# A change to a kernel

A Trainium2 kernel in Tile for eight cores. Each change is traced through the code before it is run; then its result is given, and at the end why.

## The inputs

From the reference program:

~~~python
D_MODEL = 1024
BATCH = 1
SEQ = 1024
DEPTH = 1
D_MIX = D_MODEL
DIFF_WIDTH = D_MIX // 2
DIFF_HEADS = 4
DIFF_QK_DIM = 64
DIFF_V_DIM = DIFF_WIDTH // DIFF_HEADS
NSA_WIDTH = D_MIX - DIFF_WIDTH
NSA_HEADS = 8
NSA_HEAD_DIM = NSA_WIDTH // NSA_HEADS
NSA_KV_HEADS = 2
NSA_GROUP = NSA_HEADS // NSA_KV_HEADS
CMP_BLOCK = 32
CMP_STRIDE = 16
CMP_HIDDEN = 256
SEL_BLOCK = 64
SEL_TOPK = 8
N_LOCAL_BLOCKS = 2
FORCE_BONUS = 1000.0
WINDOW = 512
Q_BLOCK = 128
SEL_Q_BLOCK = 32
RMS_EPS = 1e-6
NEG_BIG = -1e30
COL_DIFF_Q = DIFF_HEADS * 2 * DIFF_QK_DIM
COL_DIFF_K = DIFF_HEADS * 2 * DIFF_QK_DIM
COL_DIFF_V = DIFF_WIDTH
COL_DIFF_Z = DIFF_WIDTH
COL_NSA_Q = NSA_WIDTH
COL_NSA_KV = 6 * NSA_KV_HEADS * NSA_HEAD_DIM
COL_NSA_Z = NSA_WIDTH
COL_NSA_GATE = 3 * NSA_HEADS
IN_COLS = COL_DIFF_Q + COL_DIFF_K + COL_DIFF_V + COL_DIFF_Z + COL_NSA_Q + COL_NSA_KV + COL_NSA_Z + COL_NSA_GATE
kernel_name = 'hymba_diffattn_nsa_block'
_drawn_inputs = setup_float32
def setup_float32(seed: int = 0) -> dict:
    key = jax.random.key(0)
    ks = jax.random.split(key, 20)
    f32 = jnp.float32
    nrm = lambda k, shape, s: jax.random.normal(k, shape, f32) * s
    return {
        'x': nrm(ks[0], (BATCH, SEQ, D_MODEL), 1.0),
        'norm_g': 1.0 + nrm(ks[1], (DEPTH, D_MODEL), 0.02),
        'w_in': nrm(ks[2], (DEPTH, D_MODEL, IN_COLS), D_MODEL ** -0.5),
        'diff_q_norm_g': 1.0 + nrm(ks[3], (DEPTH, DIFF_QK_DIM), 0.02),
        'diff_k_norm_g': 1.0 + nrm(ks[4], (DEPTH, DIFF_QK_DIM), 0.02),
        'diff_lambda_q1': nrm(ks[5], (DEPTH, DIFF_QK_DIM), 0.1),
        'diff_lambda_k1': nrm(ks[6], (DEPTH, DIFF_QK_DIM), 0.1),
        'diff_lambda_q2': nrm(ks[7], (DEPTH, DIFF_QK_DIM), 0.1),
        'diff_lambda_k2': nrm(ks[8], (DEPTH, DIFF_QK_DIM), 0.1),
        'diff_subln_g': 1.0 + nrm(ks[9], (DEPTH, DIFF_V_DIM), 0.02),
        'nsa_q_norm_g': 1.0 + nrm(ks[10], (DEPTH, NSA_HEAD_DIM), 0.02),
        'nsa_k_norm_g': 1.0 + nrm(ks[11], (DEPTH, 3, NSA_HEAD_DIM), 0.02),
        'cmp_pos': nrm(ks[12], (DEPTH, 2, CMP_BLOCK, NSA_HEAD_DIM), 0.1),
        'cmp_w1': nrm(ks[13], (DEPTH, 2, CMP_BLOCK * NSA_HEAD_DIM, CMP_HIDDEN), (CMP_BLOCK * NSA_HEAD_DIM) ** -0.5),
        'cmp_b1': nrm(ks[14], (DEPTH, 2, CMP_HIDDEN), 0.01),
        'cmp_w2': nrm(ks[15], (DEPTH, 2, CMP_HIDDEN, NSA_HEAD_DIM), CMP_HIDDEN ** -0.5),
        'w_out': nrm(ks[16], (DEPTH, D_MIX, D_MODEL), D_MIX ** -0.5),
    }
def setup_float32(seed=0):
    import zlib
    import numpy as np
    out = dict(_drawn_inputs(seed))
    spreads = {}
    factors = {'norm_g': 3.926,
     'diff_q_norm_g': 7.458,
     'diff_k_norm_g': 8.0,
     'diff_lambda_q1': 200.0,
     'diff_lambda_q2': 2.972,
     'diff_lambda_k2': 4.558,
     'diff_subln_g': 23.568,
     'nsa_q_norm_g': 8.0,
     'nsa_k_norm_g': 8.0,
     'cmp_pos': 5.695,
     'cmp_b1': 36.641}
    for name, (base, spread) in spreads.items():
        noise = np.random.default_rng([zlib.crc32(name.encode()), seed]).standard_normal(out[name].shape)
        drawn = base * np.exp(spread * noise) if base else spread * noise
        out[name] = __import__('jax').numpy.asarray(drawn.astype(out[name].dtype))
    for name, factor in factors.items():
        out[name] = (out[name] * factor).astype(out[name].dtype)
    return out
def setup_inputs():
    return {k: jnp.asarray(v).astype(jnp.bfloat16) for k, v in setup_float32(0).items()}
~~~

## The kernel

This version passes the check below. Parts that the changes do not touch are left out, as marked.

~~~python
import collections
import functools
import itertools
from contextlib import ExitStack
import numpy as np
import concourse.bass as bass
import concourse.tile as tile
from concourse import mybir
from concourse.kernels.custom_comms.operand import DstId, remote_transfer
from concourse.libnrt import PhysicalAddress, logical_to_physical_core_id
from concourse.replica_groups import get_dma_mask_from_physical
F16, BF16, F32 = mybir.dt.float16, mybir.dt.bfloat16, mybir.dt.float32
ACT = mybir.ActivationFunctionType
OP = mybir.AluOpType
AX = mybir.AxisListType
EPS = 1e-6
BIG = 32768.0
KA = 128
C_DQ, C_DK, C_DV, C_KSW, C_KCV, C_VSW, C_NQ, C_NZ, C_NG, C_DZ, C_END = (
    0, 256, 512, 768, 896, 1024, 1152, 1408, 1664, 1688, 1944)
T_ID, T_BIG, T_BD, T_C4, T_W4, T_CMP, T_END = 0, 128, 256, 384, 512, 640, 1144
M_W, M_C, M_D, M_END = 0, 128, 640, 1152
NEG = -1e30
def input_shard_spec():
    return {}
def _rows(b0, b1):
    while b0 < b1:
        n = min(b1 - b0, {0: 4, 1: 1, 2: 2, 3: 1}[b0 % 4])
        yield b0, b0 + n
        b0 += n
def _peer(arm, r):
    phys = logical_to_physical_core_id(arm.logical - arm.logical % 8 + r, arm.node_id_4)
    return PhysicalAddress.from_phys(phys, node_id=arm.node_id_4)
def _tables():
# ... lines 35 to 45 left out
    for j in range(4):
# ... lines 47 to 50 left out
        s16[j, :, T_C4:T_C4 + 128] = np.tile(neg(posn[:, None] <= qpos[None, :]), (1, 4))
        s16[j, :, T_W4:T_W4 + 128] = np.tile(neg(posn[:, None] > qpos[None, :]), (1, 4))
        late = np.where(posn[None, :] <= qpos[:, None], 0.0, NEG)
        msk[j, :, M_W:M_W + 128] = np.tile(np.where(posn[None, :] > qpos[:, None], 0.0, NEG), (4, 1))
        msk[j, :, M_C + 384:M_C + 512] = np.tile(late, (4, 1))
# ... lines 56 to 61 left out
        f32[j, :, 0:32] = np.tile(np.eye(32), (4, 1))
# ... lines 63 to 72 left out
        f32[j, :, 112] = np.tile(qpos >= 31, 4)
# ... lines 74 to 83 left out
def kernel(tc, ins, outs):
# ... lines 85 to 94 left out
    MM = nc.tensor.matmul
    nc.scalar.preload_act_table_set("natural_log_exp_and_others")
    groups = [list(range(8))]
    with tc.sbuf_pool(name="cst", bufs=1) as cst, tc.sbuf_pool(name="wk", bufs=2) as wk, \
            ExitStack() as stk:
        ps = None
        def T(shape, dt, name):
            return cst.tile(shape, dt, name=name)
        def one_ps(dt=F32, name="one"):
            return ps.tile([128, 512 if dt == F32 else 1024], dt, name=name, tag="one")
        def sm_ps(dt=F32, name="sm"):
            return ps.tile([128, 512 if dt == F32 else 1024], dt, name=name, tag="one")
        def acc_ps(name="acc"):
            return ps.tile([128, 512], F32, name=name, tag="acc", bufs=3)
# ... lines 109 to 112 left out
        wt = cst.tile([128, 8, C_END], BF16, name="wt", tag="w")
# ... lines 114 to 122 left out
        for Th in range(2):
# ... lines 124 to 129 left out
        ld(pr2[5:9, :], ins["cmp_b1"][0].rearrange("v (h p) -> (v h) p", p=128))
        def wload(dst, n, off):
            sp(wt[:, :, dst:dst + n], w_in[:, :, bass.ds(off, n)])
        g64 = gg * 64
# ... lines 134 to 150 left out
        qS, qW = T([128, 8, 4, 32], F16, "qS"), T([128, 8, 4, 32], F16, "qW")
        qD = T([128, 4, 8, 32], F16, "qD")
        fl = lambda ap: ap.rearrange("p b h i -> p (b h i)")
        kSf, kWf = fl(kS[:]), fl(kW[:])
# ... lines 155 to 158 left out
        def late_loads(q):
# ... lines 160 to 174 left out
            for k, n in enumerate(("diff_lambda_q1", "diff_lambda_k1", "diff_lambda_q2", "diff_lambda_k2")):
                q(lamv[:, k, :], ins[n][0:1, :].to_broadcast([128, 64]))
        epsb = T([128, 2], F32, "epsb")
        nc.vector.memset(epsb[:, 0:1], 64 * EPS)
# ... lines 179 to 182 left out
        hs = T([128, 4, 64], F16, "hs")
        nc.gpsimd.memset(hs[:, :, 63:64], 0.0)
        e2v = T([128, 2, 2, 65], F16, "e2v")
        e3v = T([128, 2, 2, 129], F16, "e3v")
        nc.vector.memset(e2v[:, :, :, 64:65], 1.0)
        nc.vector.memset(e3v[:, :, :, 128:129], 1.0)
        nc.vector.memset(kDf[96:128, 0:2], 1.0)
        nc.gpsimd.memset(kWf[96:128, :], 1.0)
        nc.gpsimd.memset(fl(qW[96:128]), 0.0)
        nc.gpsimd.memset(kDf[96:128, 2], 1.0)
        nc.gpsimd.memset(kDf[96:128, 3], 1.0)
        nc.gpsimd.memset(qDf[96:128], 0.0)
        nc.gpsimd.memset(fl(qS[96:128]), 0.0)
        nc.gpsimd.memset(kSf[96:128, :], 1.0)
        EN = mybir.EngineType
        STT = nc.vector.scalar_tensor_tensor
        TT = nc.vector.tensor_tensor
# ... lines 200 to 203 left out
        vD = T([128, 4, 2, 2, 129], F16, "vD")
        recv = {n: T([128, w], F16, n) for n, w in (("r0", 512), ("rD1", 256), ("rN1", 256))}
        everys = [T([128, 8, 512], BF16, f"every{k}") for k in range(2)]
        cc = stk.enter_context(tc.collective(
            replica_groups=groups, sems=8,
            shared_outs=[t[:] for t in (land1, land2, land3, vSW, vD, *recv.values(), *everys)]))
        sems = iter(cc.sems)
        ps = stk.enter_context(tc.psum_pool(name="ps", bufs=5))
        man = tc.manual_schedule(engines={EN.PE, EN.Activation, EN.DVE})
# ... lines 213 to 220 left out
        def xsq(b, dve=False):
            sq = wk.tile([128, 1024], F16, name="sq")
            if dve:
                nc.vector.tensor_tensor_reduce(sq[:], xb[:, b, :], xb[:, b, :], 1.0, 0.0, OP.mult, OP.add, ssq[:, b:b + 1])
            else:
                nc.scalar.activation(sq[:], xb[:, b, :], ACT.Square, accum_out=ssq[:, b:b + 1])
            nc.scalar.activation(rx[:, b:b + 1], ssq[:, b:b + 1], ACT.Ln, bias=epsb[:, 1:2], scale=1.0 / 1024)
            nc.scalar.activation(rx[:, b:b + 1], rx[:, b:b + 1], ACT.Exp, scale=-0.5)
        def xtp(b):
            xs = wk.tile([128, 1024], F16, name="xs")
            nc.vector.tensor_scalar(xs[:], xb[:, b, :], rx[:, b:b + 1], None, OP.mult)
            tp = tps[b] = one_ps(F16, "tp")
            for dt in range(8):
                nc.tensor.transpose(tp[:, dt * 128:dt * 128 + 128], xs[:, dt * 128:dt * 128 + 128], ident)
        def xev(b):
            TT(xT[:, :, b, :], tps[b][:].rearrange("p (t q) -> p t q", t=8),
               gvf[:, 8:16].unsqueeze(2).to_broadcast([128, 8, 128]), OP.mult)
        own = lambda dt: xT[:, dt].rearrange("p b q -> p (b q)")
        def proj(c0, n, rhs, pt=None, k0=0):
            pt = pt or (acc_ps() if c0 != C_KCV else one_ps())
            for k in range(k0, n // 256):
                for dt in range(8):
                    MM(pt[:, 256 * k:256 * k + 256], wt[:, dt, c0 + 128 * k:c0 + 128 * k + 128], rhs(dt), start=dt == 0, stop=dt == 7)
            return pt[:, :n]
        def vproj(c0, n):
            pt = one_ps()
            for t in range(2):
                for dt in range(8):
                    MM(pt[:, n * t:n * t + n], xT[:, dt, t, :], wt[:, dt, c0:c0 + n], start=dt == 0, stop=dt == 7)
            return pt[:, :2 * n]
        def square(pt, n):
            q2 = wk.tile([128, 512], BF16, name="q2")
            nc.scalar.activation(q2[:, :n], pt, ACT.Square)
            return q2
        def rstd(q2, n):
            s_ = one_ps(name="sp")
            MM(s_[:, :n], bd64, q2[:, :n], start=True, stop=True)
            rs = wk.tile([128, 512], F32, name="rs")
            nc.scalar.activation(rs[:, :n], s_[:, :n], ACT.Ln, bias=epsb[:, 0:1])
            nc.scalar.activation(rs[:, :n], rs[:, :n], ACT.Exp, scale=-0.5)
            return rs
        def sigmoid(e, eng=nc.vector):
            eng.tensor_scalar(e, e, 1e18, 1.0, OP.min, OP.add)
            nc.scalar.activation(e, e, ACT.Ln)
            nc.scalar.activation(e, e, ACT.Exp, scale=-1.0)
        def group_gather(land, mine, vland=None, vmine=None):
            sem = next(sems)
            for arm in tc.SwitchCoreId([EN.Pool], n=256):
                me = arm.logical % 8
                sends, vsends = [], []
                for k in range(4):
# ... lines 272 to 274 left out
                    to = [DstId(rid=pa.rid, pnc=pa.pnc)]
                    sends.append(remote_transfer(dst_ids=to, dma_engine_mask=sum(1 << e for e in engines),
                                                 remote_sem=sem.sem, src=mine, dst=land[:, me % 4, :]))
                    for b, e in enumerate(engines if vland is not None else ()):
                        r = 32 * (me % 4)
                        vsends.append(remote_transfer(
# ... lines 281 to 284 left out
                if vsends:
                    cc.remote_dma_fused(vsends)
            if vland is None:
                cc.wait_inc(sem, 16, acquire=[land[:]])
            else:
                cc.wait_inc(sem, 32, acquire=[land[:], vland[:]])
        def gather_first(land, mine):
            sem = next(sems)
            for arm in tc.SwitchCoreId([EN.Pool], n=256):
                me = arm.logical % 8
                total = sum(bin(get_dma_mask_from_physical(_peer(arm, k).phys, _peer(arm, 0).phys)).count("1")
                            for k in range(8))
                pa = _peer(arm, 0)
# ... lines 298 to 306 left out
        def warm_up(n):
            for _ in range(n):
                MM(warm[:, 0:384], ident, c16[:, 0:384], start=True, stop=True)
# ... lines 310 to 316 left out
        xev(0)
        TT(xT[:, 4:8, 1, :], tps[1][:, 512:1024].rearrange("p (t q) -> p t q", t=4),
           gvf[:, 12:16].unsqueeze(2).to_broadcast([128, 4, 128]), OP.mult)
        for dt in range(4):
            nc.scalar.activation(xT[:, dt, 1, :], tps[1][:, 128 * dt:128 * dt + 128], ACT.Copy, scale=gvf[:, 8 + dt:9 + dt])
        kvA, kvB = T([128, 256], F16, "kvA"), T([128, 256], F16, "kvB")
        warm_up(6)
        pt = proj(C_KCV, 256, own)
        for k, dst in enumerate((kvA, kvB)):
            TT(dst[:].rearrange("p (m s) -> p m s", s=4), pt.rearrange("p (m s) -> p m s", s=4),
               gvf[:, 4 * k:4 * k + 4].unsqueeze(1).to_broadcast([128, 64, 4]), OP.add)
        pk = proj(C_KSW, 256, own)
        q2k = square(pk, 256)
        hp_ = [one_ps(name="hps%d" % kv) for kv in range(2)]
        for ht in range(2):
            for s in range(8):
                src = kvA if s < 4 else kvB
                for kv in range(2):
                    sl = slice(64 * kv, 64 * kv + 64)
# ... lines 336 to 345 left out
        nc.vector.tensor_copy(gv2[:, 0:9], prp[:, 0:9])
        nc.vector.tensor_scalar(gk[:], gv2[:, 1:5], 8.0, None, OP.mult)
        e2k = T([128, 256], F16, "e2k")
        rsk = rstd(q2k, 256)
        STT(e2k[:], pk, gk[:, 2:3], rsk[:, :256], OP.mult, OP.mult)
        nc.vector.memset(c16[0:1, T_C4:T_C4 + 2], 0.0)
        nc.scalar.copy(e2v[:, :, :, 0:64], pv.rearrange("p (t h d) -> p t h d", t=2, h=2))
# ... lines 353 to 358 left out
        rsd = rstd(q2d, 512)
        STT(e3k[:], pdk, gk[:, 0:1], rsd[:], OP.mult, OP.mult)
        nc.scalar.copy(e3v[:, :, :, 0:128], pdv.rearrange("p (t h d) -> p t h d", t=2, h=2))
        group_gather(land3, e3k[:], vD, e3v)
# ... lines 363 to 367 left out
        u = T([128, 2, 256], F32, "u")
        TT(u[:, 0, :].rearrange("p (k m) -> p k m", k=4), hq[:, 0:256].rearrange("p (k m) -> p k m", k=4),
           gv2[:, 5:9].unsqueeze(2).to_broadcast([128, 4, 64]), OP.add)
        nc.scalar.activation(u[:, 1, :], u[:, 0, :], ACT.Exp, scale=-1.0)
        pdq_ = acc_ps()
        proj(C_DQ, 256, own, pdq_)
# ... lines 374 to 377 left out
        hT = T([128, 2, 2, 64], F16, "hT")
        TT(hT[:].rearrange("p a b m -> p (a b m)"), u[:, 0, :], u[:, 1, :], OP.mult)
        nc.vector.tensor_copy(kW[0:64], l2(slice(64, 128)))
        for h in range(4):
            sl, c0 = slice(64 * (h % 2), 64 * (h % 2) + 64), 256 * (h // 2)
            v = lambda a: a.rearrange("p (b i) -> p b i", i=32)
            STT(qS[0:64, :, h, :], v(pnq[sl, c0:c0 + 256]), gv2[sl, 2:3], v(rsn[sl, c0:c0 + 256]), OP.mult, OP.mult)
        q2q = square(pdq, 512)
        nc.vector.tensor_copy(qW[0:64], qS[0:64])
        later = collections.deque()
        zD = T([128, 2, 256], F32, "zD")
        zN = T([128, 2, 256], F32, "zN")
        gN = T([128, 2, 3, 4], F32, "gN")
        zst = {}
        def zproj(key, c0, n, t):
            pt = one_ps(name="zps")
            for dt in range(8):
                MM(pt[:, :n], xT[:, dt, t, :], wt[:, dt, c0:c0 + n], start=dt == 0, stop=dt == 7)
            th = wk.tile([128, 280], F32, name="th", bufs=4)
            zc = wk.tile([128, 256], F32, name="zc", bufs=4)
            nc.scalar.activation(th[:, :n], pt[:, :n], ACT.Exp, scale=-1.0)
            nc.scalar.copy(zc[:], pt[:, 0:256])
            zst[key] = zc, th
        def clamp(key):
            e = zst[key][1][:, :280 if key[0] == "n" else 256]
            nc.vector.tensor_scalar(e, e, 1e18, 1.0, OP.min, OP.add)
        def zsig(key):
            e = zst[key][1][:, :280 if key[0] == "n" else 256]
            nc.scalar.activation(e, e, ACT.Ln)
            nc.scalar.activation(e, e, ACT.Exp, scale=-1.0)
        def zfin_n(Th):
            zc, th = zst["n", Th]
            nc.gpsimd.tensor_tensor(zN[:, Th, :], th[:, 0:256], zc[:], OP.mult)
            nc.gpsimd.tensor_copy(gN[:, Th].unsqueeze(2),
                                  th[:, 256:280].rearrange("p (c g h) -> p c g h", c=3, g=2)[:, :, bass.ds(gg, 1), :])
        def zfin_d(Th):
            zc, th = zst["d", Th]
            zd = zD[:, Th, :].rearrange("p (h d) -> p h d", h=2)
            nc.gpsimd.tensor_tensor(zD[:, Th, :], th[:, 0:256], zc[:], OP.mult)
            nc.gpsimd.tensor_tensor(zd, zd, sgf[:].unsqueeze(1).to_broadcast([128, 2, 128]), OP.mult)
        def row_max(dst, lq, kf, tiles):
            for k, (o, e, m) in enumerate(tiles):
                n = 128 * (e - o)
                S = one_ps(name="S")
                MM(S[:, 0:n], lq, kf[0:KA, 128 * o:128 * e], start=True, stop=True)
                d = dst[:, k:k + 1]
                if m is None:
                    nc.vector.tensor_reduce(d, S[:, 0:n], AX.X, OP.max)
                else:
                    scr = wk.tile([128, 512], BF16, name="scr")
                    nc.vector.tensor_tensor_reduce(scr[:, 0:n], S[:, 0:n], cm16[:, m:m + n], 1.0, -3e38, OP.add, OP.max, d)
                yield 0.53 * n, 1.05 * n + 70
        nms = {n: T([128, 8, 2], F16, "nm" + n) for n in "wsd"}
        def max_row(name, Th, put):
            nm = nms[name][:, 4 * Th:4 * Th + 4]
            if Th:
                TT(nm[:, :, 0:1], nm[:, :, 0:1], nm[:, :, 1:2], OP.max)
            yield
            mr = one_ps(name="mr")
            for k in range(4):
                MM(mr[96:97, 128 * k:128 * k + 128], nm[:, k, 0:1], ident, start=True, stop=True)
            yield
            put(mr[96:97, :])
            yield
        def nsa_max(kf, qt, win, name, Th):
            for b in range(4 * Th, 4 * Th + 4):
                if b < 4:
                    tiles = [(0, b + 1, M_C + 384 - 128 * b)]
                elif win:
                    tiles = [(b - 4, b, M_W), (b, b + 1, M_C + 384)]
                else:
                    tiles = [(0, 4, None), (4, b + 1, M_C + 384 - 128 * (b - 4))]
                yield from row_max(nms[name][:, b], qt[0:KA, b].rearrange("p h i -> p (h i)"), kf, tiles)
            yield from max_row(name, Th, lambda r: nc.scalar.mul(
                qt[96:97, 4 * Th:4 * Th + 4].rearrange("p b h i -> p (b h i)"), r, -1.0))
        def diff_max(Th):
            for c in range(4):
                yield from row_max(nms["d"][:, 4 * Th + c], qDf[0:KA, c, 128 * Th:128 * Th + 128], kDf[:, c],
                                   [(0, 4, None), (4, 8, M_D)] if Th else [(0, 4, M_D)])
            yield from max_row("d", Th, lambda r: nc.scalar.mul(
                qDf[96:97, :, 128 * Th:128 * Th + 128], r.rearrange("p (h q) -> p h q", h=4), -1.0))
        def run(g):
            for _ in g:
                pass
        def flush():
            while later:
                later.popleft()()
        def weave(main, side, rate):
            side, credit = iter(side), 0.0
            for _ in main:
                if later:
                    later.popleft()()
                credit += rate
                while credit >= 1:
                    credit -= 1
                    next(side, None)
        zproj(("n", 0), C_NZ, 280, 0)
        kcp = one_ps(name="kcp")
        for ht in range(2):
            MM(kcp[0:64, 0:63], w2[:, 0, ht, :], hT[:, 0, ht, 0:63], start=ht == 0, stop=ht == 1)
        for ht in range(2):
            MM(kcp[0:63, 64:128], hT[:, 1, ht, 0:63], w2[:, 1, ht, :], start=ht == 0, stop=ht == 1)
        k2 = wk.tile([64, 64], BF16, name="k2")
        nc.scalar.activation(k2[:, 0:63], kcp[0:64, 0:63], ACT.Square)
        zproj(("n", 1), C_NZ, 280, 1)
        ksp = one_ps(name="ksp")
        MM(ksp[0:64, 0:63], bd64[0:64, 0:64], k2[:, 0:63], start=True, stop=True)
        krs = wk.tile([64, 64], F32, name="krs")
        nc.scalar.activation(krs[:, 0:63], ksp[0:64, 0:63], ACT.Ln, bias=epsb[0:64, 0:1])
        nc.scalar.activation(krs[:, 0:63], krs[:, 0:63], ACT.Exp, scale=-0.5)
        kc = T([64, 64], F16, "kc")
        STT(kc[:, 0:63], kcp[0:64, 0:63], gk[0:64, 3:4], krs[:, 0:63], OP.mult, OP.mult)
        vc = T([64, 64], F16, "vc")
        nc.vector.tensor_copy(vc[0:63, :], kcp[0:63, 64:128])
        rsq = rstd(q2q, 512)
        w0 = nsa_max(kWf, qW, True, "w", 0)
        for _ in range(4):
            next(w0)
        for hd in range(2):
            for c in range(2):
                kcopy = (nc.gpsimd if hd else nc.vector).tensor_copy(
                    kD[0:64, 2 * hd + c], land3[64 * c:64 * c + 64, :, 256 * hd:256 * hd + 256].rearrange(
                        "p j (b i) -> p b j i", b=8))
        with tc.issue_after(kcopy.ins):
            nc.gpsimd.tensor_copy(kS[0:64], l2(slice(0, 64)))
        pc16 = T([128, 8, 63], F16, "pc16")
        sc = one_ps(name="sc")
        MM(sc[:, 0:504], bigI, mCmp, start=True, stop=True)
        for b in range(8):
            MM(sc[:, 63 * b:63 * b + 63], qS[0:64, b].rearrange("p h i -> p (h i)"), kc[:, 0:63],
               start=False, stop=True, skip_group_check=True)
        sc3 = sc[:, 0:504].rearrange("p (b c) -> p b c", b=8)
        cm = T([128, 8], F32, "cm")
        nc.vector.tensor_reduce(cm[:], sc3, AX.X, OP.max, negate=True)
        run(w0)
        pc, cs = T([128, 8, 63], F32, "pc"), T([128, 8], F32, "cs")
        for b in range(8):
            nc.scalar.activation(pc[:, b, :], sc3[:, b, :], ACT.Exp, bias=cm[:, b:b + 1], accum_out=cs[:, b:b + 1])
        for hd in range(2):
            for c in range(2):
                sl = slice(64 * c, 64 * c + 64)
                cs_ = slice(256 * hd, 256 * hd + 256)
                STT(qDf[0:64, 2 * hd + c], pdq[sl, cs_], gv2[sl, 0:1], rsq[sl, cs_], OP.mult, OP.mult)
        ims = T([64, 256], F32, "ims")
        score = T([128, 2, 16], F32, "score")
# ... lines 523 to 525 left out
        def selection():
            nc.vector.reciprocal(cs[:], cs[:])
            TT(cs[:, 0:1], cs[:, 0:1], c32[:, 112:113], OP.mult)
            nc.gpsimd.tensor_tensor(pc[:], pc[:], cs[:].unsqueeze(2).to_broadcast([128, 8, 63]), OP.mult)
            nc.gpsimd.tensor_copy(pc16[:], pc[:])
            yield
            im = sm_ps(name="im")
            for b in range(8):
                MM(im[0:63, 32 * b:32 * b + 32], pc[:, b, :], c32[:, 0:32], start=True, stop=True)
            nc.vector.tensor_copy(ims[0:63, :], im[0:63, 0:256])
            yield
            ip = sm_ps(name="ip")
            for Th in range(2):
                MM(ip[:, 16 * Th:16 * Th + 16], ims[0:63, 128 * Th:128 * Th + 128], c32[0:63, 32:48], start=True, stop=True)
            fs = lambda t: t[:].rearrange("p t s -> p (t s)")
            TT(fs(score), ip[:, 0:32], c32[:, 48:80], OP.mult)
            TT(fs(score), fs(score), c32[:, 80:112], OP.add)
            for Th in range(2):
                nc.vector.max(top[:, Th, :], score[:, Th, :])
                nc.vector.match_replace(rep[:, Th, :], top[:, Th, :], score[:, Th, :], -5.0e4)
            nc.vector.tensor_scalar(fs(selb), fs(rep), -4.0e4, -30000.0, OP.is_gt, OP.mult)
            yield
            sp_ = sm_ps(F16, "selT")
            for Th in range(2):
                nc.tensor.transpose(sp_[0:16, 128 * Th:128 * Th + 128], selb[:, Th, :], ident)
            nc.vector.tensor_copy(
                qS[64:80], sp_[0:16, 0:256].rearrange("p (b i) -> p b i", i=32).unsqueeze(2).to_broadcast([16, 8, 4, 32]))
            yield
        lp = T([128, 2, 64], F32, "lp")
        nc.gpsimd.tensor_tensor(lp[:], lamv[:, 0::2, :], lamv[:, 1::2, :], OP.mult)
        sgf = T([128, 128], F32, "sgf")
        nc.gpsimd.tensor_scalar(sgf[:], sgb[:], 0.8, None, OP.mult)
        ls = T([128, 4], F32, "ls")
        lam = T([128, 1], F32, "lam")
        def lambda_():
            nc.vector.tensor_reduce(ls[:, 0:2], lp[:], AX.X, OP.add)
            nc.scalar.activation(ls[:, 2:4], ls[:, 0:2], ACT.Exp)
            STT(lam[:], ls[:, 2:3], 0.8 - 0.6, ls[:, 3:4], OP.add, OP.subtract)
        onsa = T([128, 2, 256], F32, "onsa")
        pcT = T([64, 4, 8, 32], F16, "pcT")
        gated = []
        def o_cmp():
# ... lines 568 to 570 left out
            nc.scalar.copy(pcT[0:63].rearrange("p h b i -> p b h i"), tp[0:63, :].rearrange("p (b h i) -> p b h i", b=8, h=4))
            yield
            pt = sm_ps(name="oc")
            for Th in range(2):
# ... lines 575 to 577 left out
            def gate():
                gated.append(True)
                for Th in range(2):
                    TT(onsa[:, Th, :].rearrange("p (h d) -> p h d", h=4),
                       pt[:, 256 * Th:256 * Th + 256].rearrange("p (h d) -> p h d", h=4),
                       gN[:, Th, 0, :].unsqueeze(2).to_broadcast([128, 4, 64]), OP.mult)
            later.append(gate)
            yield
        def pack(items):
            tiles, used, cur = [], 0, []
            for key, n in items:
                if used + n > 512:
                    tiles.append((used, cur))
                    used, cur = 0, []
                cur.append((key, used))
                used += n
            tiles.append((used, cur))
            return tiles
        def attend(Th, win, score, mix):
            items = []
            for kb in range(4 * Th + 4):
                lo, hi = max(kb, 4 * Th), min(kb + 5 if win else 8, 4 * Th + 4)
                items.append(((kb, lo, hi), (hi - lo) * 128))
            for used, its in pack(items):
                S = sm_ps(name="ST")
                P = wk.tile([128, 512], F16, name="P", bufs=6)
                first = True
                for (kb, lo, hi), off in its:
                    sv = S[:, off:off + (hi - lo) * 128].rearrange("p (h b i) -> p h b i", h=4, i=32)
                    for blk, m in ((kb, mC4), (kb + 4 if win else -1, mW4)):
                        if lo <= blk < hi:
                            MM(sv[:, :, blk - lo, :], bigI, m.rearrange("p (h i) -> p h i", h=4), start=first, stop=True,
                               skip_group_check=True)
                            first = False
                    score(sv, kb, lo, hi, first)
                    first = False
                nc.scalar.activation(P[:, 0:used], S[:, 0:used], ACT.Exp)
                pend.append(functools.partial(mix_all, mix, P, its))
                if len(pend) > 3:
                    pend.popleft()()
                yield
        pend = collections.deque()
        def mix_all(mix, P, its):
            for (kb, lo, hi), off in its:
                mix(P, off, kb, lo, hi)
        def at_end(f):
            last = pend.pop()
            def both():
                last()
                f()
            pend.append(both)
        def nsa_out(kf, qt, br, win, name, Th, done):
            acc = acc_ps("o" + name)
            def score(sv, kb, lo, hi, first):
                MM(sv, kf[0:KA, 128 * kb:128 * kb + 128], qt[0:KA, lo:hi].rearrange("p b h i -> p h b i"),
                   start=first, stop=True, skip_group_check=True)
            def mix(P, off, kb, lo, hi):
                new = kb + 4 if win and kb > 0 else 99
                for l0, l1, st in ((lo, min(hi, new), kb == 0), (max(new, lo), hi, True)):
                    for m0, m1 in _rows(l0, l1):
                        for h in range(4):
                            c0 = off + 32 * ((hi - lo) * h + m0 - lo)
                            MM(acc[32 * (m0 - 4 * Th):32 * (m1 - 4 * Th), 65 * h:65 * h + 65],
                               P[:, c0:c0 + 32 * (m1 - m0)], vSW[:, kb % 4, kb // 4, br, :],
                               start=st and h == 0, stop=True, skip_group_check=True)
            yield from attend(Th, win, score, mix)
            at_end(lambda: later.append(lambda: done(acc)))
        def combine(acc, Th):
            if not gated:
                later.append(lambda: combine(acc, Th))
                return
            a = acc[:, 0:260].rearrange("p (h d) -> p h d", h=4)
            li = wk.tile([128, 4], F32, name="li")
            nc.vector.reciprocal(li[:].unsqueeze(2), a[:, :, 64:65])
            nc.vector.tensor_tensor(li[:], li[:], gN[:, Th, 2, :], OP.mult)
            tmp = wk.tile([128, 4, 64], F32, name="tmp")
            nc.vector.tensor_tensor(tmp[:], a[:, :, 0:64], li[:].unsqueeze(2).to_broadcast([128, 4, 64]), OP.mult)
            o = onsa[:, Th, :].rearrange("p (h d) -> p h d", h=4)
            TT(o, o, tmp[:], OP.add)
            nc.gpsimd.tensor_tensor(onsa[:, Th, :], onsa[:, Th, :], zN[:, Th, :], OP.mult)
        def finish(acc, Th, dst):
            a = acc[:, 0:260].rearrange("p (h d) -> p h d", h=4)
            li = wk.tile([128, 4], F32, name="li")
            nc.vector.reciprocal(li[:].unsqueeze(2), a[:, :, 64:65])
            tmp = wk.tile([128, 4, 64], F32, name="tmp")
            TT(tmp[:], a[:, :, 0:64], zN[:, Th, :].rearrange("p (h d) -> p h d", h=4), OP.mult)
            TT(li[:], li[:], gN[:, Th, 1, :], OP.mult)
            for h in range(4):
                STT(dst[:, 64 * h:64 * h + 64], tmp[:, h, :], li[:, h:h + 1], onsa[:, Th, 64 * h:64 * h + 64], OP.mult, OP.add)
        def diff_out(Th, od_out, done):
            accs = [acc_ps("oD%d" % hd) for hd in range(2)]
            def score(sv, kb, lo, hi, first):
                for c in range(4):
                    MM(sv[:, c], kDf[0:KA, c, 128 * kb:128 * kb + 128], qD[0:KA, c, lo:hi],
                       start=first and c == 0, stop=True, skip_group_check=True)
            def mix(P, off, kb, lo, hi):
                for hc in range(4):
                    hd, c = divmod(hc, 2)
                    for m0, m1 in _rows(lo, hi):
                        c0 = off + 32 * ((hi - lo) * hc + m0 - lo)
                        MM(accs[hd][32 * (m0 - 4 * Th):32 * (m1 - 4 * Th), 129 * c:129 * c + 129],
                           P[:, c0:c0 + 32 * (m1 - m0)], vD[:, kb % 4, kb // 4, hd, :],
                           start=kb == 0 and c == 0, stop=True, skip_group_check=True)
            yield from attend(Th, False, score, mix)
            a = [t[:, 0:258].rearrange("p (c d) -> p c d", c=2) for t in accs]
            li = wk.tile([128, 2, 2], F32, name="liD")
            od = wk.tile([128, 2, 128], F32, name="od")
            so = wk.tile([128, 4], F32, name="so")
            t1 = wk.tile([128, 2, 128], F32, name="t1")
            def inverse():
                for hd in range(2):
                    nc.vector.reciprocal(li[:, hd, :].unsqueeze(2), a[hd][:, :, 128:129])
                nc.vector.tensor_scalar(li[:, :, 1], li[:, :, 1], lam[:], None, OP.mult)
                for r in range(2):
                    nc.scalar.activation(t1[:, r, :], a[r][:, 1, 0:128], ACT.Copy, scale=li[:, r, 1:2])
            def difference():
                for r in range(2):
                    STT(od[:, r, :], a[r][:, 0, 0:128], li[:, r, 0:1], t1[:, r, :], OP.mult, OP.subtract)
                    t2 = wk.tile([128, 128], F32, name="t2")
                    nc.scalar.activation(t2[:], od[:, r, :], ACT.Square, accum_out=so[:, r:r + 1])
                nc.scalar.activation(so[:, 2:4], so[:, 0:2], ACT.Ln, bias=epsb[:, 1:2], scale=1.0 / 128)
                nc.scalar.activation(so[:, 2:4], so[:, 2:4], ACT.Exp, scale=-0.5)
            def norm():
                for r in range(2):
                    STT(od_out[:, 128 * r:128 * r + 128], od[:, r, :], so[:, 2 + r:3 + r],
                        zD[:, Th, 128 * r:128 * r + 128], OP.mult, OP.mult)
                done()
            at_end(lambda: later.extend((inverse, difference, norm)))
        def exchange(src, name):
            r_ = recv[name]
            sem = next(sems)
            inc = cc.remote_dma_broadcast_einops(r_[:], src, remote_sem=sem, rearrange="R (S a) f -> S (R a) f")
            cc.wait_inc(sem, inc, acquire=[r_[:]])
        ov = out.rearrange("(t r q) d -> t q r d", t=2, r=8)
        o0 = T([128, 512], F16, "o0")
        oD1, oN1 = T([128, 256], F16, "oD1"), T([128, 256], F16, "oN1")
        pos = {}
        def out_part(Th, r, k0, copies=(nc.vector.tensor_copy, nc.vector.tensor_copy)):
            if Th not in pos:
                pos[Th] = acc_ps("po")
            oT = wk.tile([128, 4, 16, 4], F16, name="oT", bufs=4)
            tp = sm_ps(F16, "tpo")
            for f in range(2):
                nc.tensor.transpose(tp[:, 128 * f:128 * f + 128], r[:, 128 * f:128 * f + 128], ident)
            for f, copy in enumerate(copies):
                copy(oT[:, f::2].rearrange("p k a j -> p k j a"),
                                      tp[:, 128 * f:128 * f + 128].rearrange("p (g j a) -> p g j a", g=2, j=4))
            yield
            for k in range(4):
                for nh in range(2):
                    MM(pos[Th][64 * nh:64 * nh + 64, 0:512], oT[:, k].rearrange("p a j -> p (a j)"),
                       outw["w"][:, k0 + k, 512 * nh:512 * nh + 512], start=k0 + k == 0, stop=True, skip_group_check=True)
                if k % 2:
                    yield 1100, 0
        def write(Th):
            res = T([128, 512], BF16, f"res{Th}")
            TT(res[:], pos[Th][:], outw["x"][:, Th, :], OP.add)
            every = everys[Th]
            gather_first(every, res[:])
            with tc.If(pid == 0):
                for nh in range(2):
                    nc.sync.dma_start(ov[Th][:, :, 512 * nh:512 * nh + 512], every[64 * nh:64 * nh + 64])
        def fin_s0(acc):
            finish(acc, 0, o0[:, 256:512])
            exchange(o0[:], "r0")
        def fin_s1(acc):
            finish(acc, 1, oN1)
            exchange(oN1[:], "rN1")
        def out0():
            yield from out_part(0, recv["r0"][:, 0:256], 0)
            yield from out_part(0, recv["r0"][:, 256:512], 4)
            write(0)
            yield from out_part(1, recv["rD1"][:], 0)
        chain = itertools.chain
        def zn(Th):
            zsig(("n", Th))
            zfin_n(Th)
        def zd(Th):
            zsig(("d", Th))
            zfin_d(Th)
        clamp(("n", 0))
        clamp(("n", 1))
        later.extend((lambda: zn(0), lambda: zn(1)))
        outw = {}
        def late_out():
            outw["w"] = woT = cst.tile([128, 8, C_END], BF16, name="woT", tag="w")
            sp(woT[:, :, 0:1024], w_out.rearrange("(k p) n -> p k n", p=128))
            outw["x"] = xres = T([128, 2, 512], BF16, "xres")
            for Th in range(2):
                for nh in range(2):
                    sp(xres[64 * nh:64 * nh + 64, Th, :], x[bass.ds(pid * 64 + 512 * Th, 64), 512 * nh:512 * nh + 512])
        def zdp(Th):
            zproj(("d", Th), C_DZ, 256, Th)
            later.extend((lambda: clamp(("d", Th)), lambda: zd(Th)))
            if Th == 1:
                late_out()
            yield
        sel = selection()
        def step(g):
            next(g)
            yield
        def ln():
            lambda_()
            yield
        done_max = set()
        def maxes(key, g):
            yield from g
            done_max.add(key)
        oc, d0, w1m = o_cmp(), diff_max(0), nsa_max(kWf, qW, True, "w", 1)
        def do(text):
            named = {"d": d0, "z": zd_, "s": sel, "o": oc, "w": w1m, "l": ln()}
            for k in text:
                next(named[k], None)
                yield
        zd_ = chain(zdp(0), zdp(1))
        side = chain(do("ddszdzdsdodwdwswowwsww"), maxes("d0", d0), step(ln()), maxes("w1", w1m),
                     maxes("s0", nsa_max(kSf, qS, False, "s", 0)), maxes("d1", diff_max(1)),
                     maxes("s1", nsa_max(kSf, qS, False, "s", 1)))
        def after(key, make):
            while key and key not in done_max:
                next(side, None)
            if key != "d0":
                flush()
            yield from make()
        main = chain(
            nsa_out(kWf, qW, 1, True, "w", 0, lambda a: combine(a, 0)),
            after("d0", lambda: diff_out(0, o0, lambda: None)),
            after("w1", lambda: nsa_out(kWf, qW, 1, True, "w", 1, lambda a: combine(a, 1))),
            after("s0", lambda: nsa_out(kSf, qS, 0, False, "s", 0, fin_s0)),
            after("d1", lambda: diff_out(1, oD1, lambda: exchange(oD1[:], "rD1"))))
        weave(main, side, 2.0)
        run(after("s1", lambda: iter(())))
        o0s = out0()
        weave(nsa_out(kSf, qS, 0, False, "s", 1, fin_s1), o0s, 1.0)
        while pend:
            pend.popleft()()
            if later:
                later.popleft()()
            next(o0s, None)
        run(o0s)
        flush()
        warm = one_ps(name="warm")
        warm_up(9)
        run(out_part(1, recv["rN1"][:], 4, (nc.vector.tensor_copy, nc.scalar.copy)))
        write(1)
        man.__exit__(None, None, None)
~~~

## The check

Each version is built for the chip and then run in the instruction-level simulator with its race detector on. The run must end, and the outputs must be finite and agree with the reference within bounds. A version can fail by a data race, a semaphore race, a deadlock, NaN or inf, wrong values, a read of memory that it has not written, or a refusal by the build. The simulator fills memory that was never written with NaN and refuses most reads of bytes that still belong to an earlier tile. Tile gives a tile its slot at its first write; tiles of one tag take their slots in the order in which the code first writes them, while other ready work may be reordered; a deadlock over slots is found when the kernel is built. The race detector takes semaphore waits and drains, with what follows from them, as order. Queue order serves between TensorE's matmuls and transposes, except in the row-tile case below; on another engine it does not order a compute instruction's write after an earlier compute instruction's read, whatever the distance. It also counts as data races, when nothing orders them, two engines on one PSUM bank and 32-partition quadrant, reads included; two matmuls from different row tiles of one tiling mode into one bank and quadrant; and two Pool instructions in which different Q7 cores both read or both write the same 16 partitions, the cores being counted from each operand's start partition. A wait on an engine's compute instruction covers its earlier compute instructions. Most reads of SBUF or PSUM bytes last written under another tensor's name are refused, padding included.

## Change 1, to the kernel above

~~~diff
--- before.py
+++ after.py
@@ -462,15 +462,21 @@
         def flush():
             while later:
                 later.popleft()()
-        def weave(main, side, rate):
-            side, credit = iter(side), 0.0
-            for _ in main:
+        def weave(main, side, ahead):
+            pe = dve = 0.0
+            for cost in main:
+                pe += (cost or (200, 0))[0]
                 if later:
-                    later.popleft()()
-                credit += rate
-                while credit >= 1:
-                    credit -= 1
-                    next(side, None)
+                    d = later.popleft()()
+                    if d:
+                        dve = max(dve, pe) + d
+                while dve - pe < ahead:
+                    cost = next(side, side)
+                    if cost is side:
+                        break
+                    p, d = cost or (200, 200)
+                    pe += p
+                    dve = max(dve, pe) + d
         zproj(("n", 0), C_NZ, 280, 0)
         kcp = one_ps(name="kcp")
         for ht in range(2):
@@ -613,18 +619,16 @@
                     first = False
                 nc.scalar.activation(P[:, 0:used], S[:, 0:used], ACT.Exp)
                 pend.append(functools.partial(mix_all, mix, P, its))
-                if len(pend) > 3:
-                    pend.popleft()()
-                yield
+                yield 0.56 * used + (pend.popleft()() if len(pend) > 3 else 0), 0
         pend = collections.deque()
         def mix_all(mix, P, its):
-            for (kb, lo, hi), off in its:
-                mix(P, off, kb, lo, hi)
+            return sum(mix(P, off, kb, lo, hi) for (kb, lo, hi), off in its)
         def at_end(f):
             last = pend.pop()
             def both():
-                last()
+                cost = last()
                 f()
+                return cost
             pend.append(both)
         def nsa_out(kf, qt, br, win, name, Th, done):
             acc = acc_ps("o" + name)
@@ -640,6 +644,7 @@
                             MM(acc[32 * (m0 - 4 * Th):32 * (m1 - 4 * Th), 65 * h:65 * h + 65],
                                P[:, c0:c0 + 32 * (m1 - m0)], vSW[:, kb % 4, kb // 4, br, :],
                                start=st and h == 0, stop=True, skip_group_check=True)
+                return 60 * 4 * len(list(_rows(lo, hi)))
             yield from attend(Th, win, score, mix)
             at_end(lambda: later.append(lambda: done(acc)))
         def combine(acc, Th):
@@ -651,10 +656,12 @@
             nc.vector.reciprocal(li[:].unsqueeze(2), a[:, :, 64:65])
             nc.vector.tensor_tensor(li[:], li[:], gN[:, Th, 2, :], OP.mult)
             tmp = wk.tile([128, 4, 64], F32, name="tmp")
-            nc.vector.tensor_tensor(tmp[:], a[:, :, 0:64], li[:].unsqueeze(2).to_broadcast([128, 4, 64]), OP.mult)
+            for h in range(4):
+                nc.scalar.activation(tmp[:, h, :], a[:, h, 0:64], ACT.Copy, scale=li[:, h:h + 1])
             o = onsa[:, Th, :].rearrange("p (h d) -> p h d", h=4)
-            TT(o, o, tmp[:], OP.add)
+            nc.gpsimd.tensor_tensor(o, o, tmp[:], OP.add)
             nc.gpsimd.tensor_tensor(onsa[:, Th, :], onsa[:, Th, :], zN[:, Th, :], OP.mult)
+            return 200
         def finish(acc, Th, dst):
             a = acc[:, 0:260].rearrange("p (h d) -> p h d", h=4)
             li = wk.tile([128, 4], F32, name="li")
@@ -678,6 +685,7 @@
                         MM(accs[hd][32 * (m0 - 4 * Th):32 * (m1 - 4 * Th), 129 * c:129 * c + 129],
                            P[:, c0:c0 + 32 * (m1 - m0)], vD[:, kb % 4, kb // 4, hd, :],
                            start=kb == 0 and c == 0, stop=True, skip_group_check=True)
+                return 75 * 4 * len(list(_rows(lo, hi)))
             yield from attend(Th, False, score, mix)
             a = [t[:, 0:258].rearrange("p (c d) -> p c d", c=2) for t in accs]
             li = wk.tile([128, 2, 2], F32, name="liD")
@@ -697,10 +705,11 @@
                     nc.scalar.activation(t2[:], od[:, r, :], ACT.Square, accum_out=so[:, r:r + 1])
                 nc.scalar.activation(so[:, 2:4], so[:, 0:2], ACT.Ln, bias=epsb[:, 1:2], scale=1.0 / 128)
                 nc.scalar.activation(so[:, 2:4], so[:, 2:4], ACT.Exp, scale=-0.5)
+                nc.gpsimd.tensor_tensor(od[:].rearrange("p r d -> p (r d)"), od[:].rearrange("p r d -> p (r d)"), zD[:, Th, :], OP.mult)
+                return 500
             def norm():
                 for r in range(2):
-                    STT(od_out[:, 128 * r:128 * r + 128], od[:, r, :], so[:, 2 + r:3 + r],
-                        zD[:, Th, 128 * r:128 * r + 128], OP.mult, OP.mult)
+                    nc.scalar.activation(od_out[:, 128 * r:128 * r + 128], od[:, r, :], ACT.Copy, scale=so[:, 2 + r:3 + r])
                 done()
             at_end(lambda: later.extend((inverse, difference, norm)))
         def exchange(src, name):
@@ -708,6 +717,8 @@
             sem = next(sems)
             inc = cc.remote_dma_broadcast_einops(r_[:], src, remote_sem=sem, rearrange="R (S a) f -> S (R a) f")
             cc.wait_inc(sem, inc, acquire=[r_[:]])
+            sent.add(name)
+        sent = set()
         ov = out.rearrange("(t r q) d -> t q r d", t=2, r=8)
         o0 = T([128, 512], F16, "o0")
         oD1, oN1 = T([128, 256], F16, "oD1"), T([128, 256], F16, "oN1")
@@ -747,6 +758,8 @@
             yield from out_part(0, recv["r0"][:, 0:256], 0)
             yield from out_part(0, recv["r0"][:, 256:512], 4)
             write(0)
+            while "rD1" not in sent:
+                yield 0, 2000
             yield from out_part(1, recv["rD1"][:], 0)
         chain = itertools.chain
         def zn(Th):
@@ -805,10 +818,10 @@
             after("w1", lambda: nsa_out(kWf, qW, 1, True, "w", 1, lambda a: combine(a, 1))),
             after("s0", lambda: nsa_out(kSf, qS, 0, False, "s", 0, fin_s0)),
             after("d1", lambda: diff_out(1, oD1, lambda: exchange(oD1[:], "rD1"))))
-        weave(main, side, 2.0)
+        weave(main, side, 700)
         run(after("s1", lambda: iter(())))
         o0s = out0()
-        weave(nsa_out(kSf, qS, 0, False, "s", 1, fin_s1), o0s, 1.0)
+        weave(nsa_out(kSf, qS, 0, False, "s", 1, fin_s1), o0s, 300)
         while pend:
             pend.popleft()()
             if later:
~~~

### Trace

1. Hunks in order.
 - `weave`: side work is pulled by estimated PE and DVE cost instead of a fixed rate. Emission order shifts; tags "one" (5 banks) and "acc" (3 banks) are exposed.
 - `attend`, `mix_all`, `at_end`, both `mix` functions: return costs; `attend` yields a tuple.
 - `combine`: the product moves to four ScalarE copies from PSUM, and the sum into `onsa` moves to Pool.
 - `difference`/`norm`: Pool multiplies `od` by `zD` in place; ScalarE scales by `so`.
 - `exchange`/`out0`: a host-side set `sent` and a holding loop.
 - The weave calls pass 700 and 300.

2. Are the cost values always legal Python? `yield 0.56 * used + (...), 0` is a pair. `mix_all` sums numbers, since each `mix` returns 240 or 300 times the row count, and `both` returns the cost of `last()`. In `later`, `combine` gives 200 or None, `difference` 500, the rest None, which `if d` skips. Side items yield pairs or None, replaced by `(200, 200)`. `side` is a chain or a generator, so `next(side, side)` works. No type fault.

3. How far does the first weave run? With D = dve - pe, an item (200,200) gives D = max(D-200,0)+200, which never climbs to 700 from below. Every step of `do("ddsz...")` yields None because `next(named[k], None)` drops the inner cost. All 22 steps are therefore emitted after the first main yield. A `row_max` of n=512 gives (271, 607), so two of them take D to 607 and then 943, and the loop stops. Termination is sound, and an exhausted side breaks.

4. Does that burst read anything too early? Side order itself is unchanged: first `s` writes `pc16`, then `o` uses it, fourth `s` writes `qS[64:80]`, then the s0 maxima follow. `z` runs twice; `th` and `zc` have `bufs=4` for exactly the keys n0, n1, d0, d1. `woT` takes tag "w" after the last `zproj`, and no later line reads `wt`. Before the first side step `later` has lost zn(0) and still holds zn(1); the burst adds clamp d0, zd d0, clamp d1, zd d1, gate. FIFO order keeps `gate`, which reads `gN`, behind zn(1).

5. Trips of main. w0 packs 512, 384+256+128 as tiles 512, 384, 384: three iterations, pend = 3, no pop. d0 also has three; its steps pop the w0 entries and the third appends `done(ow0)`. Six iterations remove zn0, zn1, clamp d0, zd d0, clamp d1, zd d1. `after("w1")` then flushes gate and `combine`. `gated` is set by then, so the requeue in `combine` cannot spin.

6. Can the "oc" bank, held until `gate`, deadlock "one"? Other "one" tiles have their readers emitted shortly after them, so four banks remain to turn over, and Tile takes slots from a free pool. The DVE reductions ahead of `gate` need only those four. Closed.

7. "acc" slots. ow0 is first written in d0 step 1; both oD tiles in w1 step 1; ow1 in w1 step 4, after the flush emitted `combine(ow0)`. w1 has six tiles: 384, 384, 512, 512, 384, 384. Inverse, difference and norm leave `later` after steps 3, 4, 5. `lam` is ready because `step(ln())` stands before the w1 maxima. The pattern holds at three.

8. Second weave, first trip. `out0` yields None, (1100,0), (1100,0), then the same again: D goes 200, 0, 0, never 300. So `write(0)` is emitted in iteration 1, and `yield 0, 2000` stops the pull. po0 takes the third "acc" bank beside the two oD tiles; os0 was released by `fin_s0`, emitted before the s1 flush. os1 is first written in step 4, before `difference` is emitted. Is that a cycle? `difference` follows directly, and its DVE and ScalarE inputs depend on no PE instruction after os1's first write. PE only waits.

9. Does `while "rD1" not in sent` end? s1 has seven tiles (512 five times, 384, 384). Steps 1 to 3 pop the d1 entries; iterations 3, 4, 5 run inverse, difference, norm, and norm calls `exchange`, which adds "rD1". Seven exceeds five, so the later `run(o0s)` cannot spin. `out_part(1, recv["rD1"])` is now emitted after the receive's `wait_inc`, so its read is ordered.

10. `gather_first(0)` now comes before the rD1 exchange, and Pool may sit in its wait before `od * zD`. Does anything gathered depend on that multiplication? No: it needs `o0`, r0 and `out0`, all earlier on every core. The order is the same program text on all cores, so `next(sems)` gives matching semaphores. The inside of `gather_first` is partly left out; its calls are unchanged. No cross-core cycle shows.

11. `combine` operands. ScalarE may read PSUM; `li[:, h:h + 1]` is a [128,1] F32 scale, a form `inverse` already uses. Do VectorE and ScalarE meet on the acc bank? The VectorE reciprocal reads it, then a VectorE multiply writes `li`, and ScalarE waits on that `li`; a wait on an engine's compute instruction covers its earlier compute instructions. Pool touches only `o`, `tmp`, `onsa`, `zN`, all SBUF, as the Trainium skill's PSUM page demands of GpSimd. Both Pool instructions start at partition 0, so each Q7 core works on its own 16 partitions. `finish` reads `onsa` on VectorE with a tracked dependency.

12. `difference` and `norm`. The Square activations that fill `so` read `od` and are emitted before Pool overwrites it, so the norm uses the ungated value. Tile's access history orders ScalarE read, Pool write, ScalarE read. `zD` is written by zd in iterations 4 and 6, before either `difference`. Shapes are [128,256] on both sides, and the product `od * zD * so` is the old formula with its F32 factors reordered. Output to F16 through ScalarE Copy is legal.

13. Does r0 carry complete data? `norm(0)` runs in w1 iteration 5 and writes `o0[:, 0:256]`; `fin_s0` writes the other half much later and then sends. Both are ahead of the exchange.

14. Weighing. No certain fault appears. The riskiest new access is PE's first write to os1 while both oD banks await `difference`; the `later.popleft()()` right after that step closes it. The largest remaining doubt is the earlier `write(0)` with its control-flow blocks. The expectation is that the version passes.

Verdict before the run: it passes the check (chance of passing: 80 in 100).

### Result

The version passed the check.

## Why change 1 passed

A near version produced NaN or inf:

~~~text
concourse.bass_interp.WorkerFailure: Worker process crashed during simulation: 1 (exit code 1), 2 (exit code 1), 3 (exit code 1), 4 (exit code 1), 5 (exit code 1), 6 (exit code 1), 7 (exit code 1), 8 (exit code 1)
Worker 1 raised bass_rust.NonfiniteError: tpo_2811 has 16384 nan elements, 100%
(The other workers' errors are in this exception's `raised`, and on stderr.)
~~~

From that version to this one:

~~~diff
--- before.py
+++ after.py
@@ -718,4 +718,6 @@
             inc = cc.remote_dma_broadcast_einops(r_[:], src, remote_sem=sem, rearrange="R (S a) f -> S (R a) f")
             cc.wait_inc(sem, inc, acquire=[r_[:]])
+            sent.add(name)
+        sent = set()
         ov = out.rearrange("(t r q) d -> t q r d", t=2, r=8)
         o0 = T([128, 512], F16, "o0")
@@ -757,4 +759,6 @@
             yield from out_part(0, recv["r0"][:, 256:512], 4)
             write(0)
+            while "rD1" not in sent:
+                yield 0, 2000
             yield from out_part(1, recv["rD1"][:], 0)
         chain = itertools.chain
~~~

The place most easily broken is `out0` after `write(0)`. The second `weave` pulls side items while `dve - pe < ahead`, with `ahead` 300. The six items before `write(0)` are None or `(1100, 0)`; the difference becomes 200, 0, 0, 200, 0, 0, so the first trip does not stop before `write(0)`.

Without the guard it runs on into `out_part(1, recv["rD1"][:], 0)`. At that moment `norm` for the second half has not been emitted; it is the third of the three callbacks that `diff_out` puts into `later`, and it runs in the fifth `nsa_out` iteration. So neither `exchange(oD1[:], "rD1")` nor its `cc.wait_inc(sem, inc, acquire=[r_[:]])` exists yet. Here `wait_inc` declares a count that later reads of the acquired buffer wait for; a read emitted earlier does not wait for that count, and `recv["rD1"]` is still unwritten.

The near version, which lacks only `sent.add(name)`, `sent = set()` and the loop, stopped with `tpo_2811 has 16384 nan elements, 100%`. 16384 is 128 × 128, one transpose by `out_part` of an unwritten block; the only such read that the differing lines move is that of rD1.

Here `while "rD1" not in sent` yields 2000, which ends the pull until `norm` has called `exchange`. The rule comes from the code and `wait_inc`'s declared meaning; the message confirms it.

On a chip. No chip run of this version is shown, and a pass in the simulator leaves that open.

The trace in hindsight. The forecast was right. Step 9 decided it, with step 8's count: it tied the loop to the read emitted after `wait_inc`. Step 14 nevertheless ranked os1's bank as riskiest; the near run points to the rD1 read. Step 6 holds in its scope: "Other "one" tiles have their readers emitted shortly after them". While `gate` waits, tiles such as `S`, `ST`, `mr` and `selT` get their readers in the same or the next step; `pt` is the bank that the step sets aside, and `kcp` belongs to the code before the weave. Steps 8 and 14 give the wrong reason for os1: `write(0)`, emitted in the first trip, reads po0 and so frees the third "acc" bank, and os1 need not wait for `difference`. Step 3's two reductions of n = 512 are not those that end the first pull: it ends after the third reduction of s0, of n = 384. Step 10's "Pool may sit in its wait" rested on the left-out body of `gather_first`; by default `wait_inc` holds no engine. Step 6 also rested on left-out lines of `o_cmp`. The pass settles the slot doubts and the earlier `write(0)` for the checker.

To carry over. When emission of a generator is paced by estimated cost, replay the costs to see how far the first pull runs, and check that each read of a received buffer is emitted after the `cc.wait_inc` that acquires it.
